# A change to a kernel

A Trainium2 kernel in raw Bass. Each change is traced through the code before it is run; then its result is given, and at the end why.

## The inputs

From the reference program:

~~~python
D_MODEL = 1024
BATCH = 1
SEQ = 512
DEPTH = 1
DEC_BATCH = 8
DEC_SEQ = 4
PAST_LEN = 2048
PAGE_SIZE = 128
HEAD_DIM = 64
NSA_HEADS = 8
NSA_KV_HEADS = 2
NSA_REP = NSA_HEADS // NSA_KV_HEADS
CMP_STRIDE = 16
CMP_BLOCK = 2 * CMP_STRIDE
CMP_HIDDEN = 2 * HEAD_DIM
SEL_BLOCK = 64
SEL_TOPN = 16
NSA_WINDOW = 512
NSA_QBLOCK = 64
DIL_HEADS = 4
DIL_CONFIGS = ((128, 1), (512, 4), (2048, 16))
N_DIL = 3
DIL_QBLOCK = 128
ROPE_THETA = 500000.0
ROPE_DIM = HEAD_DIM // 4
N_GROUPS = 4
EXPERTS_PER_GROUP = 8
N_EXPERTS = N_GROUPS * EXPERTS_PER_GROUP
EXPERT_TOPK = 2
EXPERT_FF = 256
MOE_BLOCK = 128
RMS_EPS = 1e-6
NSA_Q_DIM = NSA_HEADS * HEAD_DIM
NSA_KV_DIM = NSA_KV_HEADS * HEAD_DIM
DIL_DIM = DIL_HEADS * HEAD_DIM
SPLIT_POINTS = (NSA_Q_DIM,
                NSA_Q_DIM + 6 * NSA_KV_DIM,
                NSA_Q_DIM + 6 * NSA_KV_DIM + 3 * NSA_HEADS,
                NSA_Q_DIM + 6 * NSA_KV_DIM + 3 * NSA_HEADS + 3 * N_DIL * DIL_DIM)
~~~

The reference program's inputs, by name, type and shape:

~~~text
x_prompt: float32 [1, 512, 1024]
x_sample: float32 [8, 4, 1024]
cache_nsa_paged: float32 [1, 160, 128, 4, 2, 64]
cache_nsa_win: float32 [1, 8, 512, 2, 2, 64]
cache_dil_w128: float32 [1, 8, 128, 2, 4, 64]
cache_dil_w512: float32 [1, 8, 512, 2, 4, 64]
cache_dil_w2048: float32 [1, 8, 2048, 2, 4, 64]
page_table: int32 [8, 16]
norm_mix: float32 [1, 1024]
w_in: float32 [1, 1024, 5656]
cmp_pe_k: float32 [1, 32, 64]
cmp_w1_k: float32 [1, 2048, 128]
cmp_w2_k: float32 [1, 128, 64]
cmp_pe_v: float32 [1, 32, 64]
cmp_w1_v: float32 [1, 2048, 128]
cmp_w2_v: float32 [1, 128, 64]
w_branch_nsa: float32 [1, 512, 1024]
w_branch_dil: float32 [1, 256, 1024]
w_out: float32 [1, 1024, 1024]
norm_ffn: float32 [1, 1024]
router_grp_w: float32 [1, 1024, 4]
router_grp_b: float32 [1, 4]
router_exp_w: float32 [1, 1024, 32]
router_exp_b: float32 [1, 32]
expert_w_up: float32 [1, 32, 1024, 512]
expert_w_down: float32 [1, 32, 256, 1024]
norm_final: float32 [1024]
~~~

## The kernel

This version passes the check below. Parts that the changes do not touch are left out, as marked.

~~~python
import concourse.bass as bass
from concourse import mybir
from contextlib import ExitStack
import numpy as np
F32, I32, BF16 = mybir.dt.float32, mybir.dt.int32, mybir.dt.bfloat16
ALU, ACT, AX = mybir.AluOpType, mybir.ActivationFunctionType, mybir.AxisListType
P = 128
D = 1024
KD = D // P
TP, BS, SS = 512, 8, 4
TS = BS * SS
T = TP + TS
NT = TP // P
ROWS = [P] * NT + [TS]
HD, NH, KVH, REP = 64, 8, 2, 4
DH = 4
PAST, PAGE, NPAGE = 2048, 128, 16
STRIDE, CBLK = 16, 32
NCH = PAST // STRIDE
NCH_P = TP // STRIDE
QD, KVD, GD, DD = NH * HD, KVH * HD, 3 * NH, DH * HD
C_KV = QD
C_GATE = QD + 6 * KVD
# ... lines 24 to 31 left out
FLOOR = -1e29
# ... lines 33 to 45 left out
SCALE = HD ** -0.5
# ... lines 47 to 67 left out
    def __init__(self, eng, sem, base=None):
        self.eng, self.sem, self.base, self.n = eng, sem, base, 0
# ... lines 70 to 87 left out
def bc(ap, axis, shape):
    return ap.unsqueeze(axis).to_broadcast(shape)
class Program:
# ... lines 91 to 94 left out
    def sb(self, ctx, name, shape, dt=F32):
        return ctx.enter_context(self.nc.sbuf_tensor(name, shape, dt))
# ... lines 97 to 100 left out
    def ps(self, ctx, name, shape):
        return ctx.enter_context(self.nc.psum_tensor(name, shape, F32))
    def sem(self, name):
        self.used.append(self.nc.alloc_semaphore(name=name))
        return self.used[-1]
# ... lines 106 to 208 left out
    def project(self, hT, hT_rest, hS, w, wu, wr, s_w, rows, tables_loaded):
# ... lines 210 to 213 left out
        with ExitStack() as s:
# ... lines 215 to 222 left out
            with nc.Block() as block:
# ... lines 224 to 262 left out
                def copies(eng, which, copy, done, u, k):
                    for t in range(NT + 1):
                        n = 5 * u + t
                        if n % 2 == which:
                            eng.wait_ge(s_mm[u], (NT + 1) * k + t + 1 + CREDIT)
                            if t < NT:
                                copy(rows[:, t, bass.ds((2 * k + u) * WCH, WCH)], acc[:, n % 8, 0:WCH]).then_inc(done, 1)
# ... lines 270 to 303 left out
    def finish_rows(self, rows, qrot, src, kcT, vc, hT, hT_rest, sg):
# ... lines 305 to 307 left out
        with ExitStack() as s:
# ... lines 309 to 314 left out
            s_qc = self.lsem("q_copied")
# ... lines 316 to 328 left out
            with nc.Block() as block:
                @block.sync
                def _(sp):
# ... lines 332 to 335 left out
                    for t in range(NT):
                        for kg in range(4):
                            c = C_KC + kg * HD
                            sp.dma_start(src[8 * t:8 * t + 8, kg], rows[:, t, c:c + HD]).then_inc(s_src, 16)
                    next_merge_w((3, 4))
                    sp.wait_ge(s_gt, NT + 1 + CREDIT)
                    def put(dst, src):
                        self.n_rows_out += 1
                        sp.dma_start(dst, src).then_inc(self.s_rows_out, 16)
# ... lines 345 to 392 left out
                def _(act):
# ... lines 394 to 402 left out
                    for t in range(NT + 1):
                        act.copy(qrot[:ROWS[t], t, :], rows[:ROWS[t], t, 0:QD]).then_inc(s_qc, 1)
# ... lines 405 to 467 left out
                def _(pool):
                    for t in range(NT + 1):
# ... lines 470 to 472 left out
                        pool.wait_ge(s_qc, t + 1 + CREDIT)
                        pool.nop(nofuse=True)
                        rotate(pool, 0, 2 * t + 1, t, qrot[:m, t, :].rearrange("p (a h d) -> p a h d", a=1, d=HD))
    def move_cache(self, sp, src, dst, b):
        src, dst = self.i[src][0], self.o[dst][0]
# ... lines 478 to 484 left out
    def first_loads(self, rows, gain, w):
# ... lines 486 to 494 left out
        with nc.Block() as block:
# ... lines 496 to 500 left out
            def _(act):
                act.dma_start(gain, self.i["norm_mix"][0].partition_broadcast(P)).then_inc(s_gain, 16)
                act.dma_start(self.ident[:, :], self.c["ident"]).then_inc(s_id, 16)
# ... lines 504 to 507 left out
        def load_tables(sp):
# ... lines 509 to 516 left out
            for g in range(2):
                sp.dma_start(self.w2k[:, g, g * HD:(g + 1) * HD], self.i["cmp_w2_k"][0]).then_inc(s_c, 16)
# ... lines 519 to 553 left out
        def cast_masks(pool):
            pool.wait_ge(s_id, 16)
            pool.wait_ge(s_m, 16)
            pool.tensor_copy(self.ident_b[:, :], self.ident[:, :]).then_inc(s_cast, 1)
# ... lines 558 to 569 left out
    def mask(self, name):
        a, n = MASK_AT[name]
        return self.masks_b[:, a:a + n]
# ... lines 573 to 581 left out
    def compress_pe(self, pe, b, src, call, src_ready, beside=None):
        n = b["n"]
        e0 = b["ev_per"] * call + b["ev_per"] - 4
        def transposes(kg):
            src_ready(kg)
            for half in range(2):
                pe.wait_ge(b["s_ev"][half], e0 + kg + CREDIT)
                for jj in range(4):
                    ins = pe.transpose(b["tp"][half][:, jj * n:(jj + 1) * n], src(kg, 4 * half + jj),
                                       self.ident[:n, :n])
# ... lines 592 to 613 left out
        for g in range(2):
            ins = pe.matmul(b["kp"][0:n - 1, P + g * HD:P + (g + 1) * HD], b["hid"][:, 2 + g, 0:n - 1],
                            self.w2v[:, :], start=True, stop=True)
        ins.then_inc(b["s_kv"], 1)
    def compress_copies(self, eng, copy, b, half, kg, call):
# ... lines 619 to 624 left out
        copy(b["xT"][:, kg % 2, 4 * half:4 * half + 4, :],
             b["tp"][half][:, 0:4 * n].rearrange("p (a c) -> p a c", a=4)).then_inc(b["s_ev"][half], 1)
    def compress_act(self, act, b, call, beside=None):
# ... lines 628 to 633 left out
                           ACT.Gelu_apprx_tanh, bias=self.pe_bias[:, kg // 2:kg // 2 + 1]).then_inc(b["s_g"], 1)
        self.compress_copies(act, act.copy, b, 1, 0, call)
        for kg in range(4):
            if kg < 3:
                self.compress_copies(act, act.copy, b, 1, kg + 1, call)
            if beside is not None:
                beside(kg)
            gelu(kg)
    def compress_dve(self, dve, b, call, kT, v, beside=None):
        n = b["n"]
        for kg in range(4):
            self.compress_copies(dve, dve.tensor_copy, b, 0, kg, call)
            if beside is not None:
                beside(kg)
        dve.wait_ge(b["s_kv"], call + 1 + CREDIT)
        dve.tensor_copy(kT, b["kp"][:, 0:n - 1]).then_inc(b["s_out"], 1)
        dve.tensor_copy(v, b["kp"][0:n - 1, P:2 * P]).then_inc(b["s_out"], 1)
    def prompt_nsa(self, rows, qrot, kcT, vc, spare, oT):
        nc = self.nc
        NC = NCH_P - 1
        PAIRS = NH // 2
        U = 2 * NT
        N = PAIRS * U
# ... lines 657 to 679 stand in the diff
            s_kc = self.sem("pn_cmp_kT_copied")
            s_z = self.sem("pn_zeroed")
            s_vz = self.sem("pn_cmp_v_placed")
            s_ks = self.sem("sample_tables_loaded")
            s_qt = self.sem("pn_q_transposed")
            s_qc = [self.sem("pn_qT_raw_copied"), self.sem("pn_qT_rot_copied")]
            s_cs = self.sem("pn_cmp_scores_ready")
            s_cd = self.sem("pn_cmp_differences_ready")
# ... lines 688 to 694 stand in the diff
            s_co = self.sem("pn_weights_ready")
            s_sc = self.sem("pn_probs_ready")
            s_t = [self.sem(f"pn_probs{hh}_transposed") for hh in range(2)]
            s_pc = [self.sem(f"pn_pT{hh}_copied") for hh in range(2)]
            s_pv = self.sem("pn_pv_done")
            s_o = self.sem("pn_o_written")
            s_dc = self.sem("pn_dve_chain")
            with nc.Block() as block:
# ... lines 703 to 771 stand in the diff
                            for kb in range(i + 1):
                                ins = pe.transpose(PT[:, hh, kb * P:(kb + 1) * P], ex[:, k % EX, hh, kb * P:(kb + 1) * P],
                                                   self.ident[:, :])
                            ins.then_inc(s_t[hh], 1)
                    def values(k):
                        c, i, j, n = step(k)
# ... lines 778 to 783 stand in the diff
                            pe.wait_ge(s_pc[hh], k + 1)
                        for kb in range(i + 1):
                            for hh in range(2):
# ... lines 787 to 824 stand in the diff
                    sp.wait_ge(s_z, 1)
# ... lines 826 to 832 stand in the diff
                @block.gpsimd
                def _(pool):
                    pool.memset(vcz[:, :, :], 0.0).then_inc(s_z, 1)
                    pool.memset(cx[:, :, :], 0.0).then_inc(s_z, 1)
                    for k in range(N):
                        n = step(k)[3]
                        pool.wait_ge(s_co, k + 1)
                        part = ex[:, k % EX, :, 0:n]
                        pool.tensor_tensor(part, part, bc(st[:, k % 8, 3, :], 2, [P, 2, n]), ALU.mult).then_inc(s_sc, 1)
                @block.scalar
                def _(act):
                    def exps(k):
                        n = step(k)[3]
                        act.wait_ge(s_nm, k + 1)
                        if k >= EX:
                            act.wait_ge(s_t[1], k - EX + 1)
                        for hh in range(2):
                            ins = act.activation(ex[:, k % EX, hh, 0:n], S[k % 2][:, hh, 0:n], ACT.Exp,
                                                 bias=st[:, k % 8, 1, hh:hh + 1], scale=SCALE,
                                                 accum_out=st[:, k % 8, 2, hh:hh + 1])
                        ins.then_inc(s_ex, 1)
                    def copy_pT(k):
                        n = step(k)[3]
                        act.wait_ge(s_t[1], k + 1)
                        if k >= 2:
                            act.wait_ge(s_pv, k - 1)
# ... lines 859 to 887 stand in the diff
                    def maxima(k):
                        n = step(k)[3]
                        dve.wait_ge(s_s, k + 1)
                        link(dve.tensor_reduce(st[:, k % 8, 0, :], S[k % 2][:, :, 0:n], AX.X, ALU.max))
                        dve.tensor_scalar(st[:, k % 8, 1, :], st[:, k % 8, 0, :], FLOOR, -SCALE, ALU.max, ALU.mult
                                          ).then_inc(s_nm, 1)
                    def weights(k):
                        c, i, j, n = step(k)
                        at = C_GATE + 6 * c + 1 + j
                        dve.wait_ge(s_ex, k + 1)
                        weight = st[:, k % 8, 3, :]
                        link(dve.reciprocal(weight, st[:, k % 8, 2, :]))
                        dve.tensor_tensor(weight, weight, rows[:, i, at:at + 4:3], ALU.mult).then_inc(s_co, 1)
                    def copy_pT(k):
                        n = step(k)[3]
                        dve.wait_ge(s_t[0], k + 1)
                        if k >= 2:
                            dve.wait_ge(s_pv, k - 1)
# ... lines 906 to 970 stand in the diff
        PAIRS = DH // 2
        U = 3 * NT
        N = PAIRS * U
        EX = 5
        ix = self.page_rows
        def step(k):
            c, r = divmod(k, U)
            i, g = divmod(r, 3)
            kb = list(range(max(i - 1, 0), i + 1)) if g == 0 else list(range(i + 1))
            return c, i, g, kb, len(kb) * P
        with ExitStack() as s:
            kT = spare.rearrange("p (c g t) -> p c g t", c=PAIRS, g=3)
            qT = self.sb(s, "pd_qT", [P, PAIRS, 3, TP])
            ex = self.sb(s, "pd_exp", [P, EX, 2, TP])
            pT = self.sb(s, "pd_pT", [P, 2, 2, TP])
            st = self.sb(s, "pd_stats", [P, 4, 5, 3, 2])
            zs = self.sb(s, "pd_sums", [P, 2, 2])
            S = [self.ps(s, f"pd_S{b}", [P, 2, 512]) for b in range(2)]
            PT = self.ps(s, "pd_PT", [P, 2, 512])
            OB = [self.ps(s, f"pd_O{b}", [P, 512]) for b in range(2)]
            O = [OB[b][:, 0:P] for b in range(2)]
            first = [(PT[:, 0, :], PT[:, 1, :]), (S[1][:, 0, :], S[1][:, 1, :]), (OB[0][:, :], OB[1][:, :])]
            s_qk = self.sem("pd_qk_transposed")
            s_qc = [self.sem("pd_qT_copied"), self.sem("pd_kT_copied")]
            s_s = self.sem("pd_scores_ready")
            s_nm = self.sem("pd_negmax_ready")
            s_ex = self.sem("pd_exp_done")
# ... lines 998 to 1002 left out
            s_pc = [self.sem(f"pd_pT{hh}_copied") for hh in range(2)]
# ... lines 1004 to 1007 left out
            with nc.Block() as block:
                @block.sync
                def _(sp):
                    for c in range(PAIRS):
                        sp.wait_ge(s_s, U * c + 1)
                        for j in range(BS // PAIRS):
                            for src, dst in (("cache_dil_w512", "dil512_sample"), ("cache_dil_w128", "dil128_sample"),
                                             ("cache_nsa_win", "nsa_win_sample")):
                                self.move_cache(sp, src, dst, BS // PAIRS * c + j)
                    sp.wait_ge(self.s_rows_out, 16 * self.n_rows_out)
                @block.gpsimd
                def _(pool):
                    for k in range(N):
                        c, i, g, kb, n = step(k)
                        pool.wait_ge(s_co, k // 3 + 1)
                        part = ex[:, k % EX, :, 0:n]
                        pool.tensor_tensor(part, part, bc(st[:, k // 3 % 4, 4, g, :], 2, [P, 2, n]), ALU.mult).then_inc(s_sc, 1)
                @block.tensor
                def _(pe):
                    def turn(c, g, qk, out):
                        at = col_q(g) + qk * DD + c * P
                        for t in range(NT):
                            ins = pe.transpose(out[:, t * P:(t + 1) * P], rows[:, t, at:at + P], self.ident[:, :])
                        ins.then_inc(s_qk, 1)
                    def turn_next(g):
                        for qk in range(2):
                            pe.wait_ge(s_pc[qk], g + 2)
                            turn(1, g, qk, PT[:, qk, :])
                    def scores(k):
                        c, i, g, kb, n = step(k)
                        k0 = kb[0] * P
                        if k >= 2:
                            pe.wait_ge(s_ex, k - 1)
                        if k % U < 3:
                            for b in range(2):
                                pe.wait_ge(s_qc[b], 3 * c + g + 1)
                        for hh in range(2):
                            r = slice(hh * HD, (hh + 1) * HD)
                            pe.matmul(S[k % 2][:, hh, 0:n], qT[r, c, g, i * P:(i + 1) * P], kT[r, c, g, k0:k0 + n], start=True, stop=False)
                        m = self.mask(f"dil{g}")
                        w = m.shape[1]
                        for hh in range(2):
                            ins = pe.matmul(S[k % 2][:, hh, 0:n], self.ident_b[:, :], m[:, w - n:w], start=False, stop=True)
                        ins.then_inc(s_s, 1)
                    def turn_probs(k):
                        c, i, g, kb, n = step(k)
                        pe.wait_ge(s_sc, k + 1)
                        for hh in range(2):
                            if k > 0:
                                pe.wait_ge(s_pc[hh], k)
                            if 2 <= k < 5:
                                pe.wait_ge(s_qc[hh], 3 + k - 1)
# ... lines 1060 to 1062 left out
                    def values(k):
# ... lines 1064 to 1067 left out
                        for hh in range(2):
                            pe.wait_ge(s_pc[hh], k + 1)
# ... lines 1070 to 1089 left out
                def _(act):
                    def exps(k):
# ... lines 1092 to 1099 left out
                        ins.then_inc(s_ex, 1)
                    def group_factors(u):
                        act.wait_ge(s_df, u + 1)
                        d = st[:, u % 4, 3].rearrange("p g h -> p (g h)")
                        act.activation(d, d, ACT.Exp, scale=SCALE).then_inc(s_ed, 1)
                    def copy_pT(k):
# ... lines 1106 to 1109 left out
                        act.copy(pT[:, k % 2, 1, 0:n], PT[:, 1, 0:n]).then_inc(s_pc[1], 1)
                    for g in range(3):
                        act.wait_ge(s_qk, 2 * g + 2)
                        act.copy(kT[:, 0, g, :], first[g][1]).then_inc(s_qc[1], 1)
                    for k in range(-6, N):
# ... lines 1115 to 1120 left out
                        if 1 <= k < 4:
                            act.wait_ge(s_qk, 6 + 2 * k)
                            act.copy(kT[:, 1, k - 1, :], PT[:, 1, :]).then_inc(s_qc[1], 1)
                @block.vector
                def _(dve):
                    link = Link(dve, s_dc)
                    def maxima(k):
                        c, i, g, kb, n = step(k)
                        at = k // 3 % 4
                        dve.wait_ge(s_s, k + 1)
                        link(dve.tensor_reduce(st[:, at, 0, g, :], S[k % 2][:, :, 0:n], AX.X, ALU.max))
                        dve.tensor_scalar(st[:, at, 1, g, :], st[:, at, 0, g, :], -SCALE, None, ALU.mult).then_inc(s_nm, 1)
                    def max_differences(u):
                        link(dve.tensor_reduce(zs[:, 0, :], st[:, u % 4, 0].rearrange("p g h -> p h g"), AX.X, ALU.max))
                        dve.tensor_tensor(st[:, u % 4, 3], st[:, u % 4, 0], bc(zs[:, 0, :], 1, [P, 3, 2]), ALU.subtract).then_inc(s_df, 1)
                    def weights(u):
                        factor, weight = st[:, u % 4, 3], st[:, u % 4, 4]
                        dve.wait_ge(s_ex, 3 * u + 3)
# ... lines 1139 to 1142 left out
                        dve.tensor_tensor(weight, factor, bc(zs[:, 1, :], 1, [P, 3, 2]), ALU.mult).then_inc(s_co, 1)
                    def copy_pT(k):
# ... lines 1145 to 1148 left out
                        dve.tensor_copy(pT[:, k % 2, 0, 0:n], PT[:, 0, 0:n]).then_inc(s_pc[0], 1)
                    def copy_o(u):
                        c, i = divmod(u, NT)
                        dve.wait_ge(s_pv, 3 * u + 3)
                        dve.tensor_copy(oT[:, QD // P + c, i * P:(i + 1) * P], O[u % 2]).then_inc(s_o, 1)
                    for g in range(3):
                        dve.wait_ge(s_qk, 2 * g + 1)
                        dve.tensor_copy(qT[:, 0, g, :], first[g][0]).then_inc(s_qc[0], 1)
# ... lines 1157 to 1159 left out
                    for k in range(-6, N):
# ... lines 1161 to 1170 left out
                        if 1 <= k < 4:
                            dve.wait_ge(s_qk, 6 + 2 * k - 1)
                            dve.tensor_copy(qT[:, 1, k - 1, :], PT[:, 0, :]).then_inc(s_qc[0], 1)
                    copy_o(N // 3 - 1)
    def dilated_buffers(self):
        at = (self.nc.sbuf_top - 4 * 4 * SS * 2 * DD) // 32 * 32
# ... lines 1177 to 1183 left out
    def sample_queries(self, rows, qrot):
# ... lines 1185 to 1187 left out
        with ExitStack() as s:
# ... lines 1189 to 1195 left out
            s_tr, s_cp = self.sem("sq_rows_turned"), self.sem("sq_queries_copied")
# ... lines 1197 to 1204 left out
            with nc.Block() as block:
# ... lines 1206 to 1209 left out
                def _(pe):
# ... lines 1211 to 1214 left out
                    for n in range(len(jobs) + 2):
                        if n < len(jobs):
                            tl, j, kind, src = jobs[n]
# ... lines 1218 to 1220 left out
                            pe.matmul(sel[n % 4][:, 0:src.shape[1]], e, src, start=True, stop=True).then_inc(s_sel, 1)
                        if n - 2 in turned:
# ... lines 1223 to 1225 left out
                            if before >= 2:
                                pe.wait_ge(s_cp, before - 1)
# ... lines 1228 to 1233 left out
                def _(act):
                    for m in turned:
# ... lines 1236 to 1238 left out
                        if kind == "nsa":
                            act.copy(self.qT_nsa[:, tl, j, :], tr[before % 2][:, 0:P]).then_inc(s_cp, 1)
                        else:
                            act.copy(self.qT_dil[:, tl, 2 * (j - 2):2 * (j - 2) + 2, :],
                                     tr[before % 2][:, 0:2 * P].rearrange("p (a r) -> p a r", a=2)).then_inc(s_cp, 1)
                @block.vector
                def _(dve):
                    link = Link(dve, s_v)
                    for n, (tl, j, kind, _) in enumerate(jobs):
# ... lines 1248 to 1251 left out
                        if kind == "nsa":
# ... lines 1253 to 1255 left out
                            dve.tensor_reduce(c.rearrange("p (g d) -> p g d", g=KVH),
                                              r.rearrange("p (g r d) -> p g d r", g=KVH, r=REP),
                                              AX.X, ALU.add).then_inc(s_row, 1)
                        elif kind == "dil":
                            dve.tensor_tensor(r[:, 0:DD].rearrange("p (h d) -> p h d", h=DH),
                                              ps[:, 0:DD].rearrange("p (h d) -> p h d", h=DH),
                                              bc(k("hm_d"), 2, [P, DH, HD]), ALU.mult).then_inc(s_row, 1)
                        else:
# ... lines 1264 to 1266 left out
                            dve.tensor_reduce(self.gate_rows[:, tl, :],
                                              r[:, 0:GD].rearrange("p (h x) -> p x h", h=NH), AX.X, ALU.add).then_inc(s_row, 1)
# ... lines 1269 to 1278 left out
    def sample_dilated(self, oT):
# ... lines 1280 to 1283 left out
        with ExitStack() as s:
# ... lines 1285 to 1288 left out
            kT = self.sb(s, "sd_kT", [P, 2, 4, 512])
            qT = self.sb(s, "sd_qT", [P, 6, P])
# ... lines 1291 to 1313 left out
            s_ex = self.lsem("sd_exp_done")
# ... lines 1315 to 1498 left out
    def sample_nsa(self, oT):
# ... lines 1500 to 1504 left out
        KEYS = PAST + TS
        with ExitStack() as s:
            raw = self.sb(s, "sn_raw", [P, 2, STRIDE, 4 * KVD])
            arr = self.sb(s, "sn_arranged", [P, 2, STRIDE, HD])
            kT = self.sb(s, "sn_kT", [P, STRIDE, P])
            vs = self.sb(s, "sn_v", [P, 4, STRIDE, KVD])
            vc = self.sb(s, "sn_vc", [N1, 4, KVD])
            kc = self.sb(s, "sn_kc", [P, N1])
            S = self.sb(s, "sn_scores", [P, KEYS])
# ... lines 1514 to 1519 left out
            qT = self.sb(s, "sn_qT", [P, 2, P])
# ... lines 1521 to 1538 left out
            s_cs = self.lsem("sn_cmp_scored")
# ... lines 1540 to 1543 left out
            s_ex = self.lsem("sn_exp_done")
            s_pc = self.lsem("sn_p_cmp_ready")
# ... lines 1546 to 1719 left out
                        link(dve.tensor_tensor(big[:, 1, :], big[:, 1, :], k("before"), ALU.mult))
# ... lines 1721 to 1754 left out
    def mix_places(self):
        at = -(-self.nc.sbuf_base // 32) * 32
# ... lines 1757 to 1769 left out
    def mix(self, oT, x2, gain, places, wu, wd, h2T, h2, sq, lg):
# ... lines 1771 to 1773 left out
        QT = D // 4
# ... lines 1775 to 1777 left out
        with ExitStack() as s:
# ... lines 1779 to 1809 left out
            with nc.Block() as block:
# ... lines 1811 to 1915 left out
                def _(act):
                    def rms(t):
# ... lines 1918 to 1925 left out
                        act.activation(ms[:n, 0, t:t + 1], ms[:n, 0, t:t + 1], ACT.Sqrt, bias=self.eps[:n, :],
                                       scale=1.0 / D).then_inc(s_rms, 1)
# ... lines 1928 to 1939 left out
                def _(dve):
# ... lines 1941 to 1954 left out
                    def add(n):
                        t, half = divmod(n, 2)
                        dve.wait_ge(s_mt, n + 1)
                        if n < LAST:
                            part = x2[:, t, half * 512:(half + 1) * 512]
                            dve.tensor_tensor(part, ps[:, n % 3, :], part, ALU.add).then_inc(s_xr, 1)
                            return
                        for j in range(4):
                            part = x2[:TS, t, j * QT:(j + 1) * QT]
# ... lines 1964 to 1997 left out
        def sb(name, shape, dt=F32):
            return self.sb(s, "rt_" + name, shape, dt)
# ... lines 2000 to 2011 left out
        before = sb("before", [P, NE * NE])
# ... lines 2013 to 2392 left out
    def finish(self, x2, wt):
# ... lines 2394 to 2396 left out
        with ExitStack() as s:
# ... lines 2398 to 2405 left out
            with nc.Block() as block:
# ... lines 2407 to 2430 left out
                def _(act):
                    for t in range(NT + 1):
# ... lines 2433 to 2436 left out
                        act.activation(ms[:n, 0, t:t + 1], ms[:n, 0, t:t + 1], ACT.Sqrt, bias=self.eps[:n, :],
                                       scale=1.0 / D).then_inc(s_r, 1)
# ... lines 2439 to 2471 left out
def sample_constants():
# ... lines 2473 to 2478 left out
    g, step, rep = low // 16, low // 4 % 4, low % 4
# ... lines 2480 to 2531 left out
def decoder_layer(nc, ins, consts, outs):
    with ExitStack() as ctx:
# ... lines 2534 to 2541 left out
        p.ident = p.sb(ctx, "ident", [P, P])
# ... lines 2543 to 2552 left out
        at = 0
# ... lines 2554 to 2572 left out
        p.ident_b = p.sb(rows_life, "ident_bf16", [P, P], BF16)
# ... lines 2574 to 2576 left out
        rows = p.sb(rows_life, "rows", [P, NT + 1, C_MRG])
# ... lines 2578 to 2629 left out
        with ExitStack() as s:
# ... lines 2631 to 2635 left out
            at = (nc.sbuf_top - up - down) // 32 * 32
# ... lines 2637 to 2640 left out
            tiles = p.route_tiles(s, lg)
# ... lines 2642 to 2660 left out
    arrays, ins, consts, outs = {}, {}, {}, {}
# ... lines 2662 to 2664 left out
        ins[name] = nc.dram_tensor(f"in_{name}", a.shape, mybir.dt.from_np(a.dtype), kind="ExternalInput").ap()
# ... lines 2666 to 2674 left out
~~~

## The check

Each version is built for the chip and then run in the instruction-level simulator with its race detector on. The run must end, and the outputs must be finite and agree with the reference within bounds. A version can fail by a data race, a semaphore race, a deadlock, NaN or inf, wrong values, a read of memory that it has not written, or a refusal by the build. The simulator fills memory that was never written with NaN and refuses most reads of bytes that still belong to an earlier tile.

## Change 1, to the kernel above

~~~diff
--- before.py
+++ after.py
@@ -657,23 +657,25 @@
         EX = 3
         def step(k):
             c, r = divmod(k, U)
-            return c, r // 2, r % 2, (r // 2 + 1) * P
-        def compressed_from(c):
-            return U * c - 5 if c else -3
+            i = NT - 1 - r // 2 if c % 2 else r // 2
+            return c, i, r % 2, (i + 1) * P
         with ExitStack() as s:
             kT = self.sb(s, "pn_kT", [P, KVH, 2, TP])
             kc = self.sb(s, "pn_cmp_kT", [P, KVH, NC])
-            qT = self.sb(s, "pn_qT", [P, 2, 2, TP])
+            qT = self.sb(s, "pn_qT", [P, PAIRS, 2, TP])
             ex = spare.rearrange("p (x h t) -> p x h t", x=EX, h=2)
             pT = self.sb(s, "pn_pT", [P, 2, 2, TP])
             st = self.sb(s, "pn_stats", [P, 8, 4, 2])
-            cx = self.sb(s, "pn_cmp_exp", [P, U, 32])
-            cst = self.sb(s, "pn_cmp_stats", [P, 2, U])
-            pcT = self.sb(s, "pn_cmp_pT", [P, 2, 2, P])
+            cx = self.sb(s, "pn_cmp_exp", [P, 2, PAIRS * NT, 32])
+            cst = self.sb(s, "pn_cmp_stats", [P, 2, 2, PAIRS * NT])
+            pcT = self.sb(s, "pn_cmp_pT", [P, 2, PAIRS, P])
             vcz = self.sb(s, "pn_cmp_v_by_tile", [P, NT, KVD])
             S = [self.ps(s, f"pn_S{b}", [P, 2, 512]) for b in range(2)]
             PT = self.ps(s, "pn_PT", [P, 2, 512])
-            O = [self.ps(s, f"pn_O{b}", [P, 512])[:, 0:P] for b in range(2)]
+            O2 = self.ps(s, "pn_O", [P, 2, 512])
+            O = [O2[:, b, 0:P] for b in range(2)]
+            q_place = [PT, S[0], O2, PT]
+            cmp_scores = O2[:, :, :].rearrange("p h (u c) -> p h u c", c=32)[:, :, :, 0:NC]
             s_kt = self.sem("pn_k_transposed")
             s_k0 = [self.sem(f"pn_kT{j}_group0_copied") for j in range(2)]
             s_k1 = [self.sem(f"pn_kT{j}_copied") for j in range(2)]
@@ -688,7 +690,7 @@
             s_ce = self.sem("pn_cmp_exp_done")
             s_cp = self.sem("pn_cmp_probs_ready")
             s_ct = self.sem("pn_cmp_probs_transposed")
-            s_cc = self.sem("pn_cmp_pT_copied")
+            s_cc = [self.sem(f"pn_cmp_pT{hh}_copied") for hh in range(2)]
             s_s = self.sem("pn_scores_ready")
             s_nm = self.sem("pn_negmax_ready")
             s_ex = self.sem("pn_exp_done")
@@ -703,69 +705,65 @@
                 @block.tensor
                 def _(pe):
                     def turn_q(c):
+                        if c == 3:
+                            pe.wait_ge(s_qc[0], 1)
+                            pe.wait_ge(s_qc[1], 1)
                         for j, src in enumerate((rows, qrot)):
                             for t in range(NT):
-                                ins = pe.transpose(PT[:, j, t * P:(t + 1) * P], src[:, t, c * P:(c + 1) * P], self.ident[:, :])
+                                ins = pe.transpose(q_place[c][:, j, t * P:(t + 1) * P], src[:, t, c * P:(c + 1) * P], self.ident[:, :])
                         ins.then_inc(s_qt, 1)
                     def scores(k):
                         c, i, j, n = step(k)
                         if k >= 2:
                             pe.wait_ge(s_ex, k - 1)
+                        if k == 0:
+                            pe.wait_ge(s_k0[0], 1)
+                            for b in range(2):
+                                pe.wait_ge(s_qc[b], 2)
                         if k == 1:
                             pe.wait_ge(s_k0[1], 1)
                             for b in range(2):
                                 pe.wait_ge(s_k1[b], 1)
-                        if k % U == 0:
-                            pe.wait_ge(s_qc[1], c + 1)
-                        for cc in range(PAIRS):
-                            if k == compressed_from(cc) + 5:
-                                pe.wait_ge(s_cd, cc + 1)
                         heads = [slice(hh * HD, (hh + 1) * HD) for hh in range(2)]
                         for hh, r in enumerate(heads):
-                            pe.matmul(S[k % 2][:, hh, 0:n], qT[r, c % 2, 1, i * P:(i + 1) * P], kT[r, c // 2, j, 0:n],
+                            pe.matmul(S[k % 2][:, hh, 0:n], qT[r, c, 1, i * P:(i + 1) * P], kT[r, c // 2, j, 0:n],
                                       start=True, stop=False)
                         for hh in range(2):
                             ins = pe.matmul(S[k % 2][:, hh, n - P:n], self.ident_b[:, :], self.mask("causal"),
                                             start=False, stop=True)
                         ins.then_inc(s_s, 1)
-                    def compressed_scores(c):
-                        pe.wait_ge(s_qc[0], c + 1)
-                        if c == 0:
-                            pe.wait_ge(s_kc, 1)
-                            for b in range(2):
-                                pe.wait_ge(s_k1[b], 1)
-                        k = compressed_from(c) + 5
-                        if k >= 2:
-                            pe.wait_ge(s_ex, k - 1)
-                        CS = [S[k % 2][:, hh, 0:P] for hh in range(2)]
+                    def compressed_scores():
+                        pe.wait_ge(s_kc, 1)
+                        for b in range(2):
+                            pe.wait_ge(s_qc[b], PAIRS)
+                        for c in range(PAIRS):
+                            CS = [O2[:, hh, c * P:(c + 1) * P] for hh in range(2)]
+                            for hh in range(2):
+                                pe.matmul(CS[hh], self.ident_b[:, :], self.mask("cmp"), start=True, stop=False)
+                            for i in range(NT):
+                                for hh in range(2):
+                                    r = slice(hh * HD, (hh + 1) * HD)
+                                    ins = pe.matmul(CS[hh][:, 32 * i:32 * i + NC], qT[r, c, 0, i * P:(i + 1) * P],
+                                                    kc[r, c // 2, :], start=False, stop=i == NT - 1)
+                        ins.then_inc(s_cs, 1)
+                    def compressed_turned():
+                        pe.wait_ge(s_cp, 1)
                         for hh in range(2):
-                            pe.matmul(CS[hh], self.ident_b[:, :], self.mask("cmp"), start=True, stop=False)
-                        for i in range(NT):
-                            for hh in range(2):
-                                r = slice(hh * HD, (hh + 1) * HD)
-                                ins = pe.matmul(CS[hh][:, 32 * i:32 * i + NC], qT[r, c % 2, 0, i * P:(i + 1) * P],
-                                                kc[r, c // 2, :], start=False, stop=i == NT - 1)
-                        ins.then_inc(s_cs, 1)
-                    def compressed_turned(c):
-                        pe.wait_ge(s_cp, c + 1)
+                            pe.wait_ge(s_pc[hh], 2)
                         for hh in range(2):
-                            pe.wait_ge(s_pc[hh], compressed_from(c) + 5)
-                        for hh in range(2):
-                            ins = pe.transpose(PT[:, hh, 0:P], cx[:, hh * NT:(hh + 1) * NT, :].rearrange("p u c -> p (u c)"),
-                                               self.ident[:, :])
+                            for c in range(PAIRS):
+                                ins = pe.transpose(PT[:, hh, c * P:(c + 1) * P],
+                                                   cx[:, hh, c * NT:(c + 1) * NT, :].rearrange("p u c -> p (u c)"), self.ident[:, :])
                         ins.then_inc(s_ct, 1)
                     def turn_probs(k):
                         c, i, j, n = step(k)
                         pe.wait_ge(s_sc, k + 1)
-                        if k > 2 and k % U == 3:
+                        if k == 0:
                             for b in range(2):
-                                pe.wait_ge(s_qc[b], min(c + 2, PAIRS))
-                        if k == 0:
-                            pe.wait_ge(s_qc[0], 1)
-                            pe.wait_ge(s_qc[1], 1)
-                        for cc in range(PAIRS):
-                            if k == compressed_from(cc) + 5:
-                                pe.wait_ge(s_cc, cc + 1)
+                                pe.wait_ge(s_qc[b], PAIRS)
+                        if k == 2:
+                            for hh in range(2):
+                                pe.wait_ge(s_cc[hh], 1)
                         for hh in range(2):
                             if k > 0:
                                 pe.wait_ge(s_pc[hh], k)
@@ -778,6 +776,8 @@
                         g = slice((c // 2) * HD, (c // 2 + 1) * HD)
                         v = (C_VS, C_VW)[j] + (c // 2) * HD
                         out = [O[k // 2 % 2][hh * HD:(hh + 1) * HD, :] for hh in range(2)]
+                        if k == 0:
+                            pe.wait_ge(s_cd, 1)
                         if j == 0 and k >= 4:
                             pe.wait_ge(s_o, k // 2 - 1)
                         for hh in range(2):
@@ -787,38 +787,30 @@
                                 ins = pe.matmul(out[hh], rows[:, kb, v:v + HD], pT[:, k % 2, hh, kb * P:(kb + 1) * P],
                                                 start=j == 0 and kb == 0, stop=False)
                         if j == 1:
-                            if i == 0:
-                                pe.wait_ge(s_cc, c + 1)
                             if k == 1:
                                 pe.wait_ge(s_vz, 16 * NT)
+                                for hh in range(2):
+                                    pe.wait_ge(s_cc[hh], 1)
                             for hh in range(2):
-                                ins = pe.matmul(out[hh], vcz[:, i, g], pcT[:, c % 2, hh, :], start=False, stop=True)
+                                ins = pe.matmul(out[hh], vcz[:, i, g], pcT[:, hh, c, :], start=False, stop=True)
                         ins.then_inc(s_pv, 1)
                     for j, c in enumerate((C_KS, C_KW)):
                         for t in range(NT):
                             ins = pe.transpose(S[1][:, j, t * P:(t + 1) * P], rows[:, t, c:c + KVD], self.ident[:, :])
                         ins.then_inc(s_kt, 1)
-                    turn_q(0)
-                    pe.wait_ge(s_k0[0], 1)
+                    for c in range(PAIRS):
+                        turn_q(c)
                     for k in range(-4, N):
-                        bank_lent = any(k == compressed_from(c) + 1 for c in range(PAIRS))
-                        if k + 4 < N and not bank_lent:
+                        if k + 4 < N:
                             scores(k + 4)
+                        if k == -3:
+                            compressed_scores()
                         if 0 <= k + 1 < N:
                             turn_probs(k + 1)
                         if k >= 0:
                             values(k)
-                        if bank_lent:
-                            scores(k + 4)
-                        if k % U == 1 and k + U < N:
-                            for b in range(2):
-                                pe.wait_ge(s_pc[b], k + 2)
-                            turn_q(k // U + 1)
-                        for c in range(PAIRS):
-                            if k == compressed_from(c):
-                                compressed_scores(c)
-                            if k == compressed_from(c) + 3:
-                                compressed_turned(c)
+                        if k == 0:
+                            compressed_turned()
                 @block.sync
                 def _(sp):
                     sp.dma_start(self.ks[:, :], self.c["sample"]).then_inc(s_ks, 16)
@@ -826,7 +818,7 @@
                     for i in range(NT):
                         sp.dma_start(vcz[32 * i:32 * i + NC, i, :], vc[:, :]).then_inc(s_vz, 16)
                     for c in range(PAIRS):
-                        sp.wait_ge(s_qt, c + 1)
+                        sp.wait_ge(s_s, U * c + 1)
                         for j in range(BS // PAIRS):
                             self.move_cache(sp, "cache_dil_w2048", "dil2048_sample", BS // PAIRS * c + j)
                     sp.wait_ge(s_ks, 16)
@@ -859,29 +851,30 @@
                         act.copy(pT[:, k % 2, 1, 0:n], PT[:, 1, 0:n]).then_inc(s_pc[1], 1)
                     def copy_q(c):
                         act.wait_ge(s_qt, c + 1)
-                        act.copy(qT[:, c % 2, 1, :], PT[:, 1, :]).then_inc(s_qc[1], 1)
+                        act.copy(qT[:, c, 1, :], q_place[c][:, 1, :]).then_inc(s_qc[1], 1)
                     def copy_k(g, hh):
                         return act.copy(kT[hh * HD:(hh + 1) * HD, g, 1, :], S[1][g * HD:(g + 1) * HD, 1, :])
                     act.wait_ge(s_kt, 2)
                     copy_k(0, 0)
                     copy_k(0, 1).then_inc(s_k0[1], 1)
                     copy_q(0)
+                    copy_q(1)
                     copy_k(1, 0)
                     copy_k(1, 1).then_inc(s_k1[1], 1)
+                    copy_q(2)
+                    copy_q(3)
                     for k in range(-4, N):
                         if 0 <= k + 2 < N:
                             exps(k + 2)
+                        if k == -1:
+                            act.wait_ge(s_cd, 1)
+                            part = cx[:, :, :, 0:NC]
+                            act.activation(part, part, ACT.Exp, scale=SCALE).then_inc(s_ce, 1)
                         if k >= 0:
                             copy_pT(k)
-                        if k > 1 and k % U == 2 and k + U - 1 < N:
-                            copy_q(k // U + 1)
-                        for c in range(PAIRS):
-                            if k == compressed_from(c) + 1:
-                                act.wait_ge(s_cd, c + 1)
-                                act.activation(cx[:, :, 0:NC], cx[:, :, 0:NC], ACT.Exp, scale=SCALE).then_inc(s_ce, 1)
-                            if k == compressed_from(c) + 4:
-                                act.wait_ge(s_ct, c + 1)
-                                act.copy(pcT[:, c % 2, :, :], PT[:, :, 0:P]).then_inc(s_cc, 1)
+                        if k == 1:
+                            act.wait_ge(s_ct, 1)
+                            act.copy(pcT[:, 1], PT[:, 1, :].rearrange("p (c r) -> p c r", c=PAIRS)).then_inc(s_cc[1], 1)
                 @block.vector
                 def _(dve):
                     link = Link(dve, s_dc)
@@ -906,65 +899,61 @@
                         dve.tensor_copy(pT[:, k % 2, 0, 0:n], PT[:, 0, 0:n]).then_inc(s_pc[0], 1)
                     def copy_q(c):
                         dve.wait_ge(s_qt, c + 1)
-                        dve.tensor_copy(qT[:, c % 2, 0, :], PT[:, 0, :]).then_inc(s_qc[0], 1)
+                        dve.tensor_copy(qT[:, c, 0, :], q_place[c][:, 0, :]).then_inc(s_qc[0], 1)
                     def copy_k(g, hh):
                         return dve.tensor_copy(kT[hh * HD:(hh + 1) * HD, g, 0, :], S[1][g * HD:(g + 1) * HD, 0, :])
                     def copy_o(u):
-                        c, i = divmod(u, NT)
+                        c, i, j, n = step(2 * u)
                         dve.wait_ge(s_pv, 2 * u + 2)
                         dve.tensor_copy(oT[:, c, i * P:(i + 1) * P], O[u % 2]).then_inc(s_o, 1)
-                    def compressed_differences(c):
-                        dve.wait_ge(s_cs, c + 1)
-                        CS = [S[(compressed_from(c) + 5) % 2][:, hh, 0:P] for hh in range(2)]
+                    def compressed_differences():
+                        dve.wait_ge(s_cs, 1)
+                        link(dve.tensor_reduce(cst[:, 0], cmp_scores, AX.X, ALU.max))
+                        link(dve.tensor_scalar(cst[:, 0], cst[:, 0], FLOOR, None, ALU.max))
+                        dve.tensor_tensor(cx[:, :, :, 0:NC], cmp_scores, bc(cst[:, 0], 3, [P, 2, PAIRS * NT, NC]),
+                                          ALU.subtract).then_inc(s_cd, 1)
+                    def compressed_probs():
+                        dve.wait_ge(s_ce, 1)
+                        part = cx[:, :, :, 0:NC]
+                        link(dve.tensor_reduce(cst[:, 0], part, AX.X, ALU.add))
+                        link(dve.tensor_scalar(cst[:, 0], cst[:, 0], 1e-30, None, ALU.max))
+                        link(dve.reciprocal(cst[:, 1], cst[:, 0]))
                         for hh in range(2):
-                            ins = dve.tensor_reduce(cst[:, 0, hh * NT:(hh + 1) * NT],
-                                                    CS[hh].rearrange("p (t c) -> p t c", t=NT)[:, :, 0:NC], AX.X, ALU.max)
+                            at = C_GATE + 3 * hh
+                            weight = cst[:, 1, hh].rearrange("p (c t) -> p c t", c=PAIRS)
+                            ins = dve.tensor_tensor(weight, weight, rows[:, 0:NT, at:at + 6 * PAIRS - 5:6].rearrange("p t c -> p c t"), ALU.mult)
                         link(ins)
-                        link(dve.tensor_scalar(cst[:, 0, :], cst[:, 0, :], FLOOR, None, ALU.max))
-                        for hh in range(2):
-                            tiles = slice(hh * NT, (hh + 1) * NT)
-                            ins = dve.tensor_tensor(cx[:, tiles, 0:NC], CS[hh].rearrange("p (t c) -> p t c", t=NT)[:, :, 0:NC],
-                                                    bc(cst[:, 0, tiles], 2, [P, NT, NC]), ALU.subtract)
-                        ins.then_inc(s_cd, 1)
-                    def compressed_probs(c):
-                        dve.wait_ge(s_ce, c + 1)
-                        link(dve.tensor_reduce(cst[:, 0, :], cx[:, :, 0:NC], AX.X, ALU.add))
-                        link(dve.tensor_scalar(cst[:, 0, :], cst[:, 0, :], 1e-30, None, ALU.max))
-                        link(dve.reciprocal(cst[:, 1, :], cst[:, 0, :]))
-                        for hh in range(2):
-                            at = C_GATE + 6 * c + 3 * hh
-                            part = cst[:, 1, hh * NT:(hh + 1) * NT].unsqueeze(2)
-                            ins = dve.tensor_tensor(part, part, rows[:, 0:NT, at:at + 1], ALU.mult)
-                        link(ins)
-                        dve.tensor_tensor(cx[:, :, 0:NC], cx[:, :, 0:NC], bc(cst[:, 1, :], 2, [P, U, NC]), ALU.mult).then_inc(s_cp, 1)
+                        dve.tensor_tensor(part, part, bc(cst[:, 1], 3, [P, 2, PAIRS * NT, NC]), ALU.mult).then_inc(s_cp, 1)
                     dve.wait_ge(s_kt, 1)
                     copy_k(0, 0)
                     copy_k(0, 1).then_inc(s_k0[0], 1)
                     copy_q(0)
+                    copy_q(1)
                     copy_k(1, 0)
                     copy_k(1, 1).then_inc(s_k1[0], 1)
+                    copy_q(2)
                     for g in range(KVH):
                         for hh in range(2):
                             ins = dve.tensor_copy(kc[hh * HD:(hh + 1) * HD, g, :], kcT[g * HD:(g + 1) * HD, :])
                     ins.then_inc(s_kc, 1)
+                    copy_q(3)
                     dve.wait_ge(s_z, 2)
                     for k in range(-4, N):
-                        for c in range(PAIRS):
-                            if k == compressed_from(c) + 1:
-                                compressed_differences(c)
                         if 0 <= k + 3 < N:
                             maxima(k + 3)
+                        if k == -2:
+                            compressed_differences()
                         if k >= 0:
                             copy_pT(k)
-                        if k > 1 and k % U == 2 and k + U - 1 < N:
-                            copy_q(k // U + 1)
                         if 0 <= k + 2 < N:
                             weights(k + 2)
+                        if k == -1:
+                            compressed_probs()
+                        if k == 1:
+                            dve.wait_ge(s_ct, 1)
+                            dve.tensor_copy(pcT[:, 0], PT[:, 0, :].rearrange("p (c r) -> p c r", c=PAIRS)).then_inc(s_cc[0], 1)
                         if k > 0 and k % 2 == 0:
                             copy_o(k // 2 - 1)
-                        for c in range(PAIRS):
-                            if k == compressed_from(c) + 2:
-                                compressed_probs(c)
                     copy_o(N // 2 - 1)
     def prompt_dilated(self, rows, spare, oT):
         nc = self.nc
~~~

### Trace

1. The hunks in order.
- `step` runs tiles backwards for odd c. `compressed_from` goes.
- `qT`, `cx`, `cst`, `pcT` grow to hold all four pairs. `O` becomes two banks of one `O2`, and `q_place` and `cmp_scores` are new.
- `s_cc` becomes two semaphores.
- PE: all `turn_q` calls come first, followed by one `compressed_scores` in O2 and one `compressed_turned` in PT, with new waits.
- SP: the cache moves wait on `s_s` instead of `s_qt`.
- ACT: `copy_q(0..3)` come up front, one Exp at k=-1, one pcT copy at k=1.
- DVE: same shape, with `compressed_differences` at k=-2, probs at k=-1 and the pcT copy at k=1.

2. PSUM space. S is 2×2 banks, PT 2, O2 2: eight, as before (4+2+1+1). Each `[:, j, :]` of 512 fp32 is exactly one bank, so `O[0]` and `O[1]` still lie in separate banks.

3. SBUF growth. qT 8192→16384 B, cx 1024→4096, cst 64→256, pcT 2048→4096: +13504 B. The local total is 8192+248+16384+8192+256+4096+256+4096+2048 = 43768 B before padding. `prompt_dilated`, whose rows and spare are alive too, takes 12288+20480+8192+480+16 = 41456 B. The excess over a phase that already fits is about 2.3 KB, if the surroundings are equal. What else is live stands in left-out lines, so the full total cannot be formed. This stays a small residual risk.

4. Start of PE. The K transposes fill S[1]. `turn_q(0)` writes PT, (1) writes S[0], (2) writes O2; none of these has an earlier user inside this block. `turn_q(3)` writes PT again. Can it overwrite q0? It waits for `s_qc[0]>=1` and `s_qc[1]>=1`, the copies of q0 on DVE and ACT. Each of these semaphores has one incrementing engine in copy order, so the count names the copy. That closes it.

5. S[0] reuse. `scores(0)` (k=-4) waits for both `s_qc>=2`, so q1 has left S[0] and qT[:,0] is present; it also waits for `s_k0[0]`. `scores(1)` writes S[1] after `s_k0[1]` and both `s_k1`, so all K copies have left S[1]. Group 1 of kT is first read at k=16, later on PE. Are q2 and q3 copied by then? `compressed_scores` at k=-3 waited for `s_qc>=4`.

6. O2 reuse. `compressed_scores` waits for `s_qc[b]>=PAIRS`, which includes q2's copies. Four groups then share each bank, each with `start=True`. Does c=1's start ruin c=0? The Trainium skill's PSUM page says that `first_mm` clears bits over the bank, not data. The c loop finishes all additions of c=0 before c=1 opens, so no open partial sum is hit. Inside one c, the mask matmul sets the bits of 128 columns in bank hh and the four tile matmuls add to 31 columns each. Correct sums.

7. O2 handed to `values`. `values(0)` waits for `s_cd>=1`, which comes from the subtraction, the last DVE read of `cmp_scores`. O[1] is first written at k=2, later on the same queue. Afterwards `s_o` guards as before: k=4 needs `s_o>=1`. Writes in halves of 64 partitions touch different quadrants, so each hh may start for itself.

8. PT order. `turn_probs(0)` at k=-1 waits for `s_qc>=4`, hence q3 has left PT. `turn_probs(1)` at k=0 waits `s_pc>=1`. `compressed_turned` waits for `s_cp>=1` and both `s_pc>=2`, so probabilities 1 are out. It fills 4×128 columns in each bank. `turn_probs(2)` waits for both `s_cc>=1`. DVE reads only bank 0 and ACT bank 1, both after `s_ct`. No bank is shared.

9. Is there a cycle at start-up?
- PE k=-3 needs `copy_q(3)` and `s_kc`; both precede the DVE loop and depend only on `turn_q`.
- DVE k=-3 maxima(0); k=-2 maxima(1), then `s_cs`, which PE issued at k=-3; then weights(0), needing ACT exps(0) at its k=-2, which needs `s_nm>=1`.
- DVE k=-1: maxima(2) needs scores(2), which needs `s_ex>=1`. weights(1) needs exps(1), and `s_ce` needs ACT k=-1, which waits for `s_cd` from DVE k=-2.
- PE k=0: scores(4) needs `s_ex>=3`: ACT exps(2) at k=0, `s_nm>=3` from DVE k=-1. turn_probs(1) needs copy_pT(0) of both engines, at their k=0.
- `compressed_turned` needs copy_pT(1). On DVE k=1 this stands behind maxima(4), whose scores(4) PE issued earlier; on ACT behind exps(3), needing `s_nm>=4` (DVE k=0) and `s_t[1]>=1`.
- DVE then does weights(3), `s_ex>=4` from that same exps(3), and only then waits for `s_ct`. No engine waits for something behind its own wait.

10. Does `values(1)` have pcT? It waits for both `s_cc>=1` and `s_vz`; later trips follow on PE. pcT is written once, so no overwrite guard is needed. Likewise qT holds a slot per pair, so the removed guards on `c % 2` slots have no successor to protect.

11. Reversed tiles. c=1: k=8,9 give i=3, n=512; k=14,15 give i=0, n=128. Both j of a pair share i. Scores, mask columns `n-P:n`, exps, pool, copies and values all take n or i from `step`; weights reads `rows[:, i, ...]`. `copy_o(u)` now calls `step(2*u)`: u=4 gives c=1, i=3. The ring guards count k, not i, so changing n does not matter. The last, u=15, gives c=3, i=0. `vcz[:, i, g]` uses the same i.

12. Layout. Column `c*128+32*i` of bank hh is u=4c+i in `cmp_scores` and `cx[:, hh, 4c+i]`. A turned block for (hh,c) has rows 32i+chunk, which match vcz's rows `32*i`. cst's gate view: `at:at+19:6` gives offsets 0,6,12,18, four elements; the view [P,4,4] as (c,t) matches the weight. Old `C_GATE+6c+3hh` agrees.

13. Operands. The reduce reads [P,2,16,31] of PSUM, giving [P,2,16]. The subtraction has one PSUM tensor and one SBUF tensor, which obeys the VectorE limit of one PSUM input. Three free dims fit, and (2,16) have joint strides: 512 = 16×32. Its output is fp32 SBUF. `pcT[:, 1]` is [P,4,128], equal to the PT view. Pool touches only SBUF.

14. Padding and chains. Column 31 of cx is read by the transposes. The pool memset covers 4-D cx, and DVE waits for `s_z>=2` before writing; PE follows through `s_cp`. Within `compressed_probs` each dependent step goes through `link`. The two gate multiplies touch disjoint hh rows and `link(ins)` follows the second, on a strict FIFO engine. The DVE rewrite of cx after Exp waits for `s_ce`.

15. SP. `s_s>=U*c+1` is at most 25 of 32 increments, so it is reached, and no PE wait depends on those cache moves.

16. Weighing. The riskiest new access is O2's triple use (q2, compressed scores, outputs); `pe.wait_ge(s_qc[b], PAIRS)` and `pe.wait_ge(s_cd, 1)` close it. PT's loan is closed by `s_pc>=2` and `s_cc`. Only the unprinted SBUF total remains open, with small excess over the dilated phase. The forecast is a pass.

Verdict before the run: it passes the check (chance of passing: 88 in 100).

### Result

The version passed the check. It also gave the right result on a Trainium2 chip.

## Why change 1 passed

A near version deadlocked:

~~~text
DeadlockException: Deadlock detected!
simulate(): machine quiescent with 26 timeline(s) still parked — deadlock:
  core 0 I-2633: parked on SemWait { wait: SyncWait { sync_type: semaphore, id: 186, ant_name: Some("pn_pT0_copied"), wait_mode: sem_ge_imm, wait_value: Some(2), wait_reg: None }, receive_overhead_ns: 12 }
  core 0 I-3311: parked on SemWait { wait: SyncWait { sync_type: semaphore, id: 179, ant_name: Some("pn_scores_ready"), wait_mode: sem_ge_imm, wait_value: Some(9), wait_reg: None }, receive_overhead_ns: 0 }
[cut]
~~~

From that version to this one:

~~~diff
--- before.py
+++ after.py
@@ -808,8 +808,8 @@
                         if 0 <= k + 1 < N:
                             turn_probs(k + 1)
+                        if k >= 0:
+                            values(k)
                         if k == 0:
                             compressed_turned()
-                        if k >= 0:
-                            values(k)
                 @block.sync
                 def _(sp):
@@ -873,5 +873,5 @@
                         if k >= 0:
                             copy_pT(k)
-                        if k == 0:
+                        if k == 1:
                             act.wait_ge(s_ct, 1)
                             act.copy(pcT[:, 1], PT[:, 1, :].rearrange("p (c r) -> p c r", c=PAIRS)).then_inc(s_cc[1], 1)
@@ -950,5 +950,5 @@
                         if k == -1:
                             compressed_probs()
-                        if k == 0:
+                        if k == 1:
                             dve.wait_ge(s_ct, 1)
                             dve.tensor_copy(pcT[:, 0], PT[:, 0, :].rearrange("p (c r) -> p c r", c=PAIRS)).then_inc(s_cc[0], 1)
~~~

The easiest place to break is the loan of `PT` to the compressed probabilities. `compressed_turned` waits for `s_pc[hh]` to reach 2 on both halves. Those increments come from `copy_pT(1)` on DVE and ACT, at k = 1 of their loops. The lender's wait, `wait_ge(s_ct, 1)`, must therefore stand behind `copy_pT(1)` on each of the two engines. This version places it under `if k == 1:`, after `copy_pT(k)`.

The near version had `if k == 0:`. DVE and ACT then waited for `s_ct` right after trip 0's work. PE could not raise `s_ct` before `s_pc` reached 2, and `copy_pT(1)` stood behind the blocked waits. The message shows I-2633 parked on `pn_pT0_copied` at 2, which matches PE in `compressed_turned`. I-3311, parked on `pn_scores_ready` at 9, matches SP's `U * c + 1` for c = 1 with U = 8: a bystander. The waits of DVE and ACT are in the cut part, so they are likely, not shown.

Moving `values` ahead of `compressed_turned` does not break the cycle: `copy_pT(1)` waits for no `s_pv`. That move alone was not run. The deciding rule is read from the code: each engine works through its own waits in program order. The message agrees.

The trace in hindsight. The forecast was right. Step 9 decided it: it puts `copy_pT(1)` at k = 1 on both engines, behind `maxima(4)` and `exps(3)`, and the `s_ct` wait after them, which is exactly what the near version lacked. Recounted: 43768 B, growth 13504 B, dilated phase 41456 B, excess 2312 B, SP's largest wait 25 of 32. Step 16 ranks `O2` as the riskiest access, while the near version failed at the `PT` loan; it names that loan and its waits too, though not the trip at which they stand. Step 3 rested on left-out lines for the full SBUF total; the pass settles that the build finds space. The chip run was also right.

To carry over. When a PSUM buffer in a software-pipelined loop is lent for one extra job, find the loop trip on each copying engine that gives the increment the borrower waits for, and check that the wait for the borrower's result stands after it on that same engine.
